# Two-layer model: attention, memory attention, gated feed-forward, RWKV and convolution branches

A Trainium2 kernel in Tile, and a series of changes to it. Each change is traced through the code, then its result is given.

The kernel carries 512 tokens of width 1024 through attention, attention over a memory, a gated feed-forward layer and a second layer that merges an RWKV, a convolution and a pooling branch. Every product with a streamed weight is three matmuls over operands split into a high and a low float32r part, summed in one PSUM bank by `mm3`. Weights stream in the order of the list `units`: `w_load` fetches a raw tile, `w_conv` splits it into the `wh`/`wl` ring or, for an index in `spare_units`, into a spare tile, and `w_take` hands the weights out strictly by count. Side work such as the transposes and the RWKV recurrence is written as generators, which `tick` advances between the matmuls of the main stream. Tile gives out the buffers of each tag and places the semaphores between engines.

## The inputs

The reference program's inputs, by name, type and shape:

~~~text
x: float32 [1, 512, 1024]
mem: float32 [1, 256, 1024]
ln_g: float32 [1, 3, 1024]
ln_b: float32 [1, 3, 1024]
mix_wo: float32 [1, 1024, 1024]
sb_win: float32 [1, 1024, 3072]
fox_win: float32 [0, 1024, 3088]
fox_bf: float32 [0, 16]
ml_win: float32 [0, 1024, 3080]
ml_bi: float32 [0, 4]
ml_bf: float32 [0, 4]
gla_win: float32 [0, 1024, 3088]
gla_wa2: float32 [0, 16, 512]
gla_ba: float32 [0, 512]
gla_norm_g: float32 [0, 256]
xa_wq: float32 [1, 1024, 1024]
xa_wkv: float32 [1, 1024, 2048]
xa_wo: float32 [1, 1024, 1024]
ffn_up: float32 [1, 1024, 5632]
ffn_conv: float32 [1, 3, 1, 5632]
ffn_conv_b: float32 [1, 5632]
ffn_down: float32 [1, 2816, 1024]
pre_norm_w_2: float32 [1, 1024]
post_norm_w_2: float32 [1, 1024]
w_in_2: float32 [1, 1024, 8320]
mu_shift_2: float32 [1, 2176]
rwkv_w0_2: float32 [1, 512]
rwkv_w_up_2: float32 [1, 64, 512]
rwkv_a0_2: float32 [1, 512]
rwkv_a_up_2: float32 [1, 64, 512]
rwkv_k_k_2: float32 [1, 512]
rwkv_k_a_2: float32 [1, 512]
rwkv_r_k_2: float32 [1, 8, 64]
rwkv_gn_w_2: float32 [1, 512]
rwkv_gn_b_2: float32 [1, 512]
vres_down_2: float32 [0, 1024, 32]
vres_mu_2: float32 [0, 32]
vres_v0_2: float32 [0, 512]
vres_up_2: float32 [0, 32, 512]
conv_w_2: float32 [1, 3, 512]
pool_w_2: float32 [1, 4, 128, 128]
pool_scale_2: float32 [1, 512]
w_branch_2: float32 [1, 3, 512, 1024]
w_out_2: float32 [1, 1024, 1024]
~~~

## The kernel

This version passes the check below. Parts that the changes do not touch are left out, as marked.

~~~python
import math
import functools
from contextlib import ExitStack
import concourse.bass as bass
import concourse.tile as tile
from concourse import mybir
from concourse._compat import with_exitstack
from concourse.masks import make_identity
F32 = mybir.dt.float32
F32R = mybir.dt.float32r
I32 = mybir.dt.int32
AF = mybir.ActivationFunctionType
ALU = mybir.AluOpType
PSUM = bass.MemoryType.PSUM
P = 128
S = 512
D = 1024
KC = D // P
NT = S // P
M = 256
HD = 64
CH = 64
NCH = S // CH
NPAIR = 8
FF = 2816
NF = FF // P
ALPHA = 2.0 ** 0.25
LN_EPS = 1e-5
RMS_EPS = 1e-6
MAGIC = 0x5F3759DF
COLS = {}
_at = 0
for _n, _w in (("ffw0", 2 * NF), ("ffw1", 2 * NF), ("ffw2", 2 * NF), ("ffb", 2 * NF), ("mu", 17), ("w0", 4), ("a0", 4),
               ("k_k", 4), ("k_a", 4), ("r_k", 4), ("gn_w", 4), ("gn_b", 4), ("cw0", 4), ("cw1", 4), ("cw2", 4),
               ("pool_scale", 4), ("inv", 16)):
    COLS[_n] = _at
    _at += _w
C0 = float(math.exp(-0.5))
GN_EPS = 64e-5
def f32(ap):
    return ap.bitcast(F32)
class Split:
    def __init__(self, hi, lo):
        self.hi, self.lo = hi, lo
WAIT = {
    "quant": 1550, "turn": 4, "sn0": 1, "sn1": 4, "sn2": 5, "sn3": 3, "st0": 5, "st1": 4, "st2": 5, "st3": 4,
    "gate": 4, "p1": 2, "p2": 5, "p3": 4, "p4": 3, "ac": 2, "tk": 2, "inv": 1, "invn": 2, "pw0": 4, "pw1": 4,
    "pw2": 6, "pw3": 7, "mx": 4, "ysp": 1, "gl": 1, "xc": 10, "x1": 1, "x2": 2, "x3": 2, "so": 2, "mp": 2, "pp": 1,
    "ss": 2, "us": 3, "ye": 4, "yo": 3, "yt": 1, "at0": 1, "at1": 1, "at2": 1, "at3": 1, "at4": 1,
    "at5": 2, "mh0": 2, "mh1": 3, "mh2": 1, "mh3": 2, "mh4": 1, "mix": 2, "as7": 2, "qa": 1650, "as": 1,
}
@with_exitstack
def model_kernel(ctx: ExitStack, tc: tile.TileContext, a: dict, out: bass.AP, dbg: dict):
    nc = tc.nc
    stop = dbg.get("stop")
    V, G, A, T = nc.vector, nc.gpsimd, nc.scalar, nc.tensor
    ctx.enter_context(tc.manual_schedule())
    const = ctx.enter_context(tc.tile_pool(name="const", bufs=1))
    wp = ctx.enter_context(tc.tile_pool(name="wp", bufs=1))
    big = ctx.enter_context(tc.tile_pool(name="big", bufs=1))
    sm = ctx.enter_context(tc.tile_pool(name="sm", bufs=1))
    psp = ctx.enter_context(tc.tile_pool(name="psp", bufs=1, space=PSUM))
    ALLS = slice(None)
    tok = lambda t: slice(t * P, (t + 1) * P)
    rows = lambda c: slice(32 * c, 32 * c + 32)
    hrow = lambda e: slice(HD * e, HD * e + HD)
    c3 = lambda x: x.rearrange("p (c t) -> p c t", t=CH)
    def bank(tag, name, shape=None):
        return psp.tile(shape or [P, S], F32, tag=tag, bufs={"g": 3, "a": 2, "b": 2, "c": 1}[tag], name=name)
    def bigt(name, shape, dt=F32R):
        return big.tile(shape, dt, tag="B", bufs=5, name=name)
    def big_split(name, shape):
        return Split(bigt(name + "h", shape), bigt(name + "l", shape))
    def sub(s, *idx):
        return Split(s.hi[idx], s.lo[idx])
    units = []
# ... lines 77 to 79 left out
    RAW, CONV = 2, 4
    raw_of = [lambda: wp.tile([P, 1024], F32, tag="wr", bufs=RAW, name="wr")]
    ahead, lo_ring = [3], [V]
    def w_load():
        i = loaded[0]
        if i >= len(units) or i >= conved[0] + RAW * len(raw_of):
            return False
        raws[i] = raw_of[i % len(raw_of)]()
        u = units[i]
        nc.sync.dma_start(raws[i] if len(u.shape) == 2 else raws[i].rearrange("p (k m) -> p k m", m=M), u)
        loaded[0] += 1
        return True
    def w_conv():
# ... lines 93 to 102 left out
        else:
            w = Split(wp.tile([P, 1024], F32R, tag="wh", bufs=CONV, name="wh"),
                      wp.tile([P, 1024], F32R, tag="wl", bufs=CONV, name="wl"))
# ... lines 106 to 112 left out
        return True
    def w_take():
        i = taken[0]
        taken[0] += 1
        while i not in ready:
            w_load()
            if not w_conv():
                assert i in ready, "no room for the weights"
        return ready.pop(i)
    def w_done(n=1):
        freed[0] += n
    def pump():
        w_load()
        if conved[0] < taken[0] + ahead[0]:
            w_conv()
        w_load()
    def view(w, k, n):
        return Split(w.hi.rearrange("p (k n) -> p k n", k=k, n=n), w.lo.rearrange("p (k n) -> p k n", k=k, n=n))
    back = []
    clock = [0]
    wait = dict(WAIT, **dbg.get("wait", {}))
    quant = [wait["qa"]]
    def tick():
        for b in list(back):
# ... lines 137 to 144 left out
    def drain():
        while back:
            tick()
    def until(done):
        while not done():
            tick()
    def beside(gen, wait=0):
        back.append([gen, wait])
    def together(*gens):
        left = [[g, 0] for g in gens]
# ... lines 155 to 165 left out
    def mm(ps, l, r, start, stop):
        T.matmul(ps, l, r, start=start, stop=stop)
        clock[0] += max(r.shape[-1], 256) / 2.4
        if clock[0] >= quant[0]:
            clock[0] = 0
            return True
        return False
    def mm3(ps, pairs, start=True, stop=True, ticks=True):
        n = len(pairs)
        for z in range(3):
            for j, (l, r) in enumerate(pairs):
                due = mm(ps, (l.hi, l.hi, l.lo)[z], (r.hi, r.lo, r.hi)[z], start=start and z == 0 and j == 0,
                         stop=stop and z == 2 and j == n - 1)
                if due and ticks:
                    tick()
    def split_from(ps, hi, lo):
        A.copy(hi, ps)
        V.tensor_tensor(lo, ps, f32(hi), ALU.subtract)
    def split_to(x, hi, lo, eng=G):
        A.copy(hi, x)
        eng.tensor_tensor(lo, x, f32(hi), ALU.subtract)
        return Split(hi, lo)
    def gemm_T(ps, w, x, t0=0, t1=S):
        wv = view(w, KC, P)
        mm3(ps, [(sub(wv, ALLS, k), sub(x, ALLS, k, slice(t0, t1))) for k in range(KC)])
    def chunk(x, n=S, tag="g"):
        ps = bank(tag, "ps_chunk")
        gemm_T(ps[:, 0:n], w_take(), x, 0, n)
        w_done()
        return ps
    def chunks_by_halves(tags, x):
        pss = [bank(t, "ps_lead") for t in tags]
        ws = [w_take() for _ in tags]
        for ps, w in zip(pss, ws):
            gemm_T(ps[:, 0:256], w, x, 0, 256)
        def rest(ps, w):
            until(lambda: len(turned) == NT)
            gemm_T(ps[:, 256:S], w, x, 256, S)
            w_done()
            return ps
        return [functools.partial(rest, ps, w) for ps, w in zip(pss, ws)]
    def rsqrt(v, eps, fill=()):
        fill = list(fill)
        n = v.shape[1]
        new = lambda name: sm.tile([P, n], F32, tag=f"rs{n}", bufs=12, name=name)
        ve, nv, y, t = new("rs_v"), new("rs_n"), new("rs_y"), new("rs_t")
        V.tensor_scalar(ve, v, eps, None, ALU.add)
        V.tensor_scalar(nv, v, eps, -0.5, ALU.add, ALU.mult)
        V.tensor_scalar(y.bitcast(I32), ve.bitcast(I32), -0.5, float(MAGIC), ALU.mult, ALU.add)
        for _ in range(3):
            if n == 1:
                V.scalar_tensor_tensor(t, y, nv, y, ALU.mult, ALU.mult)
            else:
                V.tensor_tensor(t, y, y, ALU.mult)
                V.tensor_tensor(t, t, nv, ALU.mult)
            if fill:
                fill.pop(0)()
            V.scalar_tensor_tensor(y, t, 1.5, y, ALU.add, ALU.mult)
            if fill:
                fill.pop(0)()
        while fill:
            fill.pop(0)()
        return y
    def col(name, j=0, n=1):
        o = COLS[name] + j
        return colp[:, o:o + n]
    def row_param(make, src, name):
        t = make(name, [P, D])
        nc.sync.dma_start(t, src.partition_broadcast(P))
        return t
    parts = [(0, 14), (14, 22)]
    KEEP_AT = NF - 2
    POOLS = (3, 2, 1, 0)
    def rows_units(name, *steps):
        for n, cs in steps:
            for c in cs:
                if n:
                    spare_units.add(len(units))
                units.append(a[name][n, c])
    MEM_AT = 6
    for hp in range(NPAIR):
        if hp == MEM_AT:
            for u in range(2):
                spare_units.add(len(units))
                units.append(a["memT"][4 * u:4 * u + 4].rearrange("k p m -> p k m"))
        qk = [a["w_qk"][hp], a["w_qk"][NPAIR + hp]]
        v = lambda g: [a["w_v"][g, 0], a["w_v"][g, 1]]
        units += qk + v(0) if hp == 0 else qk + v((hp + 1) // 2) if hp % 2 and hp < 7 else qk
    units += [a["w_xk"][c] for c in range(8)]
    rows_units("w_o", (0, range(4)), (1, range(4)))
    units += [a["w_xv"][n, c] for n in range(2) for c in range(4)]
    units += [a["w_xq"][c] for c in range(8)]
    rows_units("w_xo", (0, range(3)), (1, range(3)), (0, [3]), (1, [3]))
    for f0, f1 in parts:
        for c in range(f0, f1):
            if c == KEEP_AT:
                rows_units("w_dn", (1, range(f0 // 2, f1 // 2)))
            units += [a["w_ff"][j] for j in (c, NF + c)]
        if f1 == NF:
            rows_units("w_dn", (0, range(f0 // 2, f1 // 2)))
        else:
            units += [a["w_dn"][n, c] for n in range(2) for c in range(f0 // 2, f1 // 2)]
    units += [a["w_in"][16]]
    units += [a["w_in"][4 * n + p] for p in (0, 1) for n in range(3)]
    units += [a["w_in"][c + i] for i in range(4) for c in (21, 25, 17, 29)]
    merge_units = lambda n: [u for d in range(0, 8, 2)
                             for u in (a["w_in"][41 + 8 * n + d], a["w_br"][n, d // 2], a["w_in"][42 + 8 * n + d])]
    units += merge_units(1)
    units += [a["w_in"][4 * n + p] for p in (2, 3) for n in range(3)]
    units += [a["w_in"][c + i] for i in POOLS for c in (33, 37)]
    units += [a["w_in"][12 + p] for p in (0, 1)]
    units += merge_units(2)
    units += [a["w_in"][12 + p] for p in (2, 3)]
    units += [a["w_in"][41 + d] for d in range(KC)] + [a["w_br"][0, d] for d in range(4)]
    rows_units("w_out", (1, range(4)), (0, range(4)))
    xT = big_split("xT", [P, KC, S])
    yT = big_split("yT", [P, NPAIR, S])
    x_raw = {}
    at_ctx = ExitStack()
    at = at_ctx.enter_context(tc.tile_pool(name="at", bufs=1))
    def att(tag, bufs, name, shape=None, dt=F32):
        return at.tile(shape or [P, S], dt, tag=tag, bufs=bufs, name=name)
    def load_x(k):
        x_raw[k] = att("w", 5, "xr")
        nc.sync.dma_start(x_raw[k], a["xT"][k])
    def conv_x(k):
        xr = x_raw.pop(k)
        A.copy(xT.hi[:, k], xr)
        V.tensor_tensor(xT.lo[:, k], xr, f32(xT.hi[:, k]), ALU.subtract)
    om = const.tile([P, 17], F32, name="om")
    oka = const.tile([P, 4], F32, name="oka")
    bd1 = const.tile([P, 2, HD], F32, name="bd1")
    bd1r = const.tile([P, 2, HD], F32R, name="bd1r")
    wup = const.tile([P, 512], F32, name="wup")
    def small_constants():
        V.tensor_scalar(om, col("mu", 0, 17), -1.0, 1.0, ALU.mult, ALU.add)
        V.tensor_scalar(oka, col("k_a", 0, 4), -1.0, 1.0, ALU.mult, ALU.add)
        nc.sync.dma_start(wup[0:64], a["w_up"])
        nc.sync.dma_start(wup[64:128], a["a_up"])
        G.memset(bd1, 0.0)
        for e in range(2):
            G.memset(bd1[hrow(e), e], 1.0)
        G.tensor_copy(bd1r, bd1)
    raw2 = [wp.tile([P, 1024], F32, tag="wr", bufs=RAW, name="wr") for _ in range(2)]
    first = [Split(wp.tile([P, 1024], F32R, tag="wh", bufs=CONV, name="wh"),
                   wp.tile([P, 1024], F32R, tag="wl", bufs=CONV, name="wl")) for _ in range(2)]
    def first_load(c, o):
        nc.sync.dma_start(raw2[c][:, o], units[c][:, o])
    def first_conv(c, o):
        A.copy(first[c].hi[:, o], raw2[c][:, o])
        V.tensor_tensor(first[c].lo[:, o], raw2[c][:, o], f32(first[c].hi[:, o]), ALU.subtract)
    FIRST = [(0, slice(0, 256)), 0, (1, slice(0, 256)), 1, (0, slice(256, 1024)), 2, (1, slice(256, 1024)), 3, 4, 5, 6, 7]
# ... lines 318 to 330 left out
    colp = const.tile([P, a["cols"].shape[1]], F32, name="colp")
    nc.sync.dma_start(colp, a["cols"])
    ident = const.tile([P, P], F32, name="ident")
    make_identity(nc, ident)
    masks = at.tile([P, 3, S], F32, name="masks")
# ... lines 336 to 339 left out
    def qk_tile(name):
        return att("qk", 7, name, dt=F32R)
    k_lo = [at.tile([P, S], F32R, name=f"kl{e}") for e in range(2)]
# ... lines 343 to 381 left out
        def scores(ps, e, i, o):
            n = (i + 1) * P
            for z, part in enumerate((k[e].hi, k[e].lo)):
                T.matmul(ps[:, o:o + n], q[e][:, tok(i)], part[:, 0:n], start=z == 0, stop=z == 1)
# ... lines 386 to 397 left out
        def group(parts):
            ps = bank("b", "ps_t", [P, 4, P])
            s = Split(att("wth", 5, "wth", dt=F32R), att("wtl", 5, "wtl", dt=F32R))
            for n, (e, i, j) in enumerate(parts):
                src, o = w[e, i]
                T.transpose(ps[:, n], src[:, o + j * P:o + (j + 1) * P], ident)
                wT.setdefault((e, j), (s, n))
            split_from(ps.rearrange("p a b -> p (a b)"), s.hi, s.lo)
# ... lines 406 to 452 left out
    for hp in range(NPAIR):
# ... lines 454 to 476 left out
        if hp < NPAIR - 1:
            drain()
        beside(attention(hp, q, k, vs[hp // 2]), wait["as"] if hp < NPAIR - 1 else wait["as7"])
    small_constants()
    quant[0] = wait["quant"]
    kT = bigt("kT", [P, 2, KC, M])
    kT = Split(kT[:, 0], kT[:, 1])
# ... lines 484 to 490 left out
    def dump(tiles):
        for k, t in enumerate(tiles):
            nc.sync.dma_start(out[k], t)
# ... lines 494 to 502 left out
    def half(t, n):
        return hres[:, t, n * 512:(n + 1) * 512]
    def row_stats(t, n):
        if n == 0:
            stats[t] = sm.tile([P, 2, 6], F32, tag="bn", bufs=4, name="bn")
        V.bn_stats(stats[t][:, n], half(t, n))
    def add_residual(ps, t, n, scale=ALPHA):
        if scale is None:
            V.tensor_tensor(half(t, n), half(t, n), ps, ALU.add)
        else:
            V.scalar_tensor_tensor(half(t, n), half(t, n), scale, ps, ALU.mult, ALU.add)
    def moments(t):
        mv = sm.tile([P, 2], F32, tag="mv", bufs=4, name="mv")
        V.bn_aggr(mv, stats[t])
        return mv
    def layer_norm(pool, t, g, b):
        mv = moments(t)
        tmp = pool.tile([P, D], F32, tag="lnt", bufs=1, name="lnt")
        def centred(o):
            o = slice(o, o + 256)
            V.scalar_tensor_tensor(tmp[:, o], hres[:, t, o], mv[:, 0:1], g[:, o], ALU.subtract, ALU.mult)
        rs = rsqrt(mv[:, 1:2], LN_EPS, [functools.partial(centred, o) for o in range(0, D, 256)])
        for n in range(2):
            cs = slice(512 * n, 512 * n + 512)
            V.scalar_tensor_tensor(half(t, n), tmp[:, cs], rs, b[:, cs], ALU.mult, ALU.add)
    def to_T(src, hT, t, c, diag=None):
        ps = bank("b", "ps_hT", [P, 4, P])
        for k in range(4):
# ... lines 531 to 537 left out
    PLAN = [((0, 1), 0, 0, 8), ((0,), 1, 0, 8), ((1,), 1, 0, 8)] + [((t,), n, 0, 8) for t in (2, 3) for n in range(2)]
    PLAN2 = [((0, 1), 0, 0, 8), ((2,), 0, 0, 8)] + [((t,), 1, 0, 8) for t in range(3)] + [((3,), n, 0, 8) for n in range(2)]
    def gemm_rows(x, finish, room, plan=PLAN, kept=()):
        ws = {}
        if room:
            spare.extend(room)
            ahead[0] = 4
        else:
            ws.update(kept)
        pss = {}
        for step in plan:
            if callable(step):
                step()
                continue
            ts, n, k0, k1 = step
            for k in range(k0, k1):
                if (n, k // 2) not in ws:
                    ws[n, k // 2] = view(w_take(), 2, 512)
                for t in ts:
                    if k == 0:
                        pss[t, n] = bank("g", "ps_rows")
                    mm3(pss[t, n], [(sub(x(k), ALLS, tok(t)), sub(ws[n, k // 2], ALLS, k % 2))], start=k == 0, stop=k == 7)
                if k % 2 and n == 0 and ts[-1] == 3:
                    w_done()
            if len(ws) == 8:
                lo_ring[0] = G
            if k1 == 8:
                for t in ts:
                    finish(t, n, pss.pop((t, n)))
        ahead[0], lo_ring[0] = 3, V
    def run_ahead(room):
        spare.extend(room)
        ahead[0] = 8
    def kept_units():
        return {(1, k): view(w_take(), 2, 512) for k in range(4)}
    def spare_in(h, l):
        h, l = (x.rearrange("p a b -> p (a b)").rearrange("p (u n) -> p u n", n=1024) for x in (h, l))
        return [Split(h[:, i], l[:, i]) for i in range(4)]
    turned = set()
    def turn(src, hT, t, diag=None):
        for c in range(2):
            to_T(src, hT(), t, c, diag)
            if c == 0:
                yield
        turned.add(t)
    xa_ctx = ExitStack()
    xa = xa_ctx.enter_context(tc.tile_pool(name="xa", bufs=1))
    def four(name, shape, dt=F32):
        return xa.tile(shape, dt, tag="four", bufs=2, name=name)
    gb1, gb = [], []
    xa_big = lambda name: xa.tile([P, KC, S], F32R, tag="hT", bufs=2, name=name)
    hT = Split(xa_big("h1Th"), xa_big("h1Tl"))
    def finish_norm(pool, gb, hT):
        def finish(t, n, ps):
            add_residual(ps, t, n)
            row_stats(t, n)
            if n == 1:
                layer_norm(pool, t, *gb)
                beside(turn(hres[:, t], hT, t), wait["turn"])
        return finish
    def eight(name, shape):
        return xa.tile(shape, F32R, tag="eight", bufs=2, name=name)
    gemm_rows(lambda k: sub(yT, ALLS, k), finish_norm(xa, gb1, lambda: hT),
              spare_in(eight("wxh", [P, 8, 512]), eight("wxl", [P, 8, 512])),
              PLAN2[:2] + [lambda: gb1.extend(row_param(four, a[n][0], n) for n in ("ln_g", "ln_b"))] + PLAN2[2:])
    vm = eight("vm", [P, 2, 2, D])
    vm = Split(vm[:, 0], vm[:, 1])
    for n in range(2):
        ws = [view(w_take(), 2, 512) for _ in range(4)]
        pss = [bank(t, "ps_v2") for t in ("gg", "gc")[n]]
        for k in range(KC):
            for m in range(2):
                mm3(pss[m], [(sub(memT, ALLS, k, tok(m)), sub(ws[k // 2], ALLS, k % 2))], start=k == 0, stop=k == KC - 1)
            if k % 2:
                w_done()
        for m in range(2):
            d = (ALLS, m, slice(n * 512, (n + 1) * 512))
            split_from(pss[m], vm.hi[d], vm.lo[d])
    if stop == "h1":
        dump([hres[:, t] for t in range(NT)])
        xa_ctx.close()
        return
    qT = big_split("qT", [P, KC, S])
    oT, attended = {}, set()
    def memory_head(h):
        pT = Split(four("pTh", [P, 2, S], F32R), four("pTl", [P, 2, S], F32R))
        prs = []
        for t0 in (0, 2):
# ... lines 626 to 629 left out
            mx, nm, sums, ri = (sm.tile([P, 2], F32, tag=n, bufs=4, name=n) for n in ("mx", "nm", "sums", "ri"))
            V.reduce_max(mx, ps, mybir.AxisListType.X)
            V.tensor_scalar(nm, mx, -1.0 / 16, None, ALU.mult)
            e = xa.tile([P, 2, M], F32, tag="e", bufs=2, name="e")
# ... lines 634 to 657 left out
    def in_turn(gens, n):
        for i in range(n):
            while len(gens) == i:
                yield
            yield from gens[i]
            yield wait["mh4"]
# ... lines 664 to 666 left out
    for c in range(KC):
        ps = chunk(hT)
        split_from(ps, qT.hi[:, c], qT.lo[:, c])
        if c % 2:
            heads.append(memory_head(c // 2))
            if c == 1:
                beside(in_turn(heads, 4))
    def after_heads():
        drain()
        gb.extend(row_param(four, a[n][1], n) for n in ("ln_g", "ln_b"))
    room = spare_in(xa_big("wxh"), xa_big("wxl"))
    h2 = {}
    def h2T():
        if not h2:
            h2["t"] = big_split("h2T", [P, KC, S])
        return h2["t"]
    def oT_of(k):
        until(lambda: k in attended)
        return oT[k]
    gemm_rows(oT_of, finish_norm(xa, gb, h2T), room,
              [((0, 1), 0, 0, 6), ((0,), 1, 0, 6), after_heads, ((0, 1), 0, 6, 8), ((0,), 1, 6, 8)] + PLAN[2:])
    hT = h2T()
    if stop == "h2":
        dump([hres[:, t] for t in range(NT)])
        xa_ctx.close()
        return
    xa_ctx.close()
    ff_ctx = ExitStack()
    ff = ff_ctx.enter_context(tc.tile_pool(name="ff", bufs=1))
    ff_row = lambda n, s: ff.tile(s, F32, name=n)
    ln_g, ln_b = (row_param(ff_row, a[n][2], n) for n in ("ln_g", "ln_b"))
    pre = row_param(ff_row, a["pre_w"][0], "pre")
    dram = ctx.enter_context(tc.tile_pool(name="dram", bufs=1, space=bass.MemoryType.DRAM))
    x2 = dram.tile([NT, P, D], F32, name="x2")
    h3 = {}
    def h3T():
        if not h3:
            h3["t"] = big_split("h3T", [P, KC, S])
        return h3["t"]
    gv = {}
    gv_big = {}
    def conv(j, ps):
        cw = lambda r: col(f"ffw{r}", j)
        c = ff.tile([P, S], F32, tag="c", bufs=6, name="c")
        A.activation(c, ps, AF.Identity, scale=cw(2), bias=col("ffb", j))
        for r in (1, 0):
            V.scalar_tensor_tensor(c[:, 2 - r:S], ps[:, 0:S - 2 + r], cw(r), c[:, 2 - r:S], ALU.mult, ALU.add)
        return c
    def gated(f, cg, cv):
        end = f == NF - 1
        A.activation(cg, cg, AF.Gelu_apprx_tanh)
        (V if end else G).tensor_tensor(cv, cg, cv, ALU.mult)
        yield wait["gl" if end else "gate"]
        if f < 8:
            if f % 4 == 0:
                gv_big[f // 4] = bigt("gvb", [P, 4, 2, S])
            g = gv_big[f // 4][:, f % 4]
        else:
            g = ff.tile([P, 2, S], F32R, tag="gv", bufs=8, name="gv")
# ... lines 726 to 728 left out
    for pi, (f0, f1) in enumerate(parts):
# ... lines 730 to 740 left out
        def gated_of(f):
            until(lambda: f in gv)
            return gv[f]
        def finish_down(t, n, ps):
            add_residual(ps, t, n, None if last else ALPHA)
            if last:
                row_stats(t, n)
                if n == 1:
                    layer_norm(ff, t, ln_g, ln_b)
                    if stop != "x2":
                        beside(second_in(t, *second_norm(t)), wait[f"sn{t}"])
        def second_norm(t):
            nc.sync.dma_start(x2[t], hres[:, t])
            ms = sm.tile([P, 2], F32, tag="ms2", bufs=4, name="ms")
            hp = ff.tile([P, D], F32, tag="hp", bufs=2, name="hp")
            for n in range(2):
                cs = slice(512 * n, 512 * n + 512)
                sq = ff.tile([P, 512], F32, tag="sq", bufs=2, name="sq")
                A.activation(sq, half(t, n), AF.Square, accum_out=ms[:, n:n + 1])
                G.tensor_tensor(hp[:, cs], half(t, n), pre[:, cs], ALU.mult)
            return ms, hp
        def second_in(t, ms, hp):
            ms2 = sm.tile([P, 1], F32, tag="ms", bufs=4, name="ms2")
# ... lines 764 to 768 left out
            else:
                diag = ff.tile([P, P], F32, tag="diag", bufs=1, name="diag")
                V.tensor_scalar(diag, ident, nx, None, ALU.mult)
            yield wait[f"st{t}"]
            yield from turn(hp, h3T, t, diag)
        if last:
            turned.clear()
            gemm_rows(lambda k: gated_of(f0 + k), finish_down, (), kept=kept)
        else:
            for n in range(2):
                pss = [bank(t, "ps_d") for t in ("aabb" if n == 0 else "gggc")]
                for f in range(f0, f1):
                    if (f - f0) % 2 == 0:
                        w = view(w_take(), 2, 512)
                    for t in range(NT):
                        mm3(pss[t], [(sub(gated_of(f), ALLS, tok(t)), sub(w, ALLS, (f - f0) % 2))], start=f == f0, stop=f == f1 - 1)
                    if (f - f0) % 2:
                        w_done()
                for t in range(NT):
                    finish_down(t, n, pss[t])
    if stop == "x2":
        dump([hres[:, t] for t in range(NT)])
        ff_ctx.close()
        return
    until(lambda: {0, 1} <= turned)
    hT = h3T()
    lead = chunks_by_halves("ggga", hT)
    until(lambda: len(turned) == NT)
    drain()
    ff_ctx.close()
    b2 = ctx.enter_context(tc.tile_pool(name="b2", bufs=1))
    def slot(name, shape=None, dt=F32):
        return b2.tile(shape or [P, S], dt, tag="p", bufs=20, name=name)
    def temp(name, shape=None, dt=F32):
        return b2.tile(shape or [P, S], dt, tag="e", bufs=6, name=name)
    def double(name):
        return b2.tile([P, NT, 4, CH], F32, tag="d", bufs=2, name=name)
    def quad(name, shape, dt=F32):
        return b2.tile(shape, dt, tag="q4", bufs=3, name=name)
    reset = b2.tile([P, NCH, CH], F32, name="reset")
    G.memset(reset, 1.0)
    G.memset(reset[:, :, 0:1], 0.0)
    tri = b2.tile([P, 2, CH], F32, name="tri")
    id64 = b2.tile([P, CH], F32, name="id64")
# ... lines 813 to 819 left out
    def proj_in():
        return lead.pop(0)() if lead else chunk(hT)
    def shifted(j, name, make):
        ps = proj_in()
        s = make(name)
        A.activation(s, ps, AF.Identity, scale=om[:, j:j + 1])
        V.scalar_tensor_tensor(s[:, 1:S], ps[:, 0:S - 1], col("mu", j), s[:, 1:S], ALU.mult, ALU.add)
        return s
    def silu(x, name, ps=False, make=temp):
        sg = make(name + "_s")
        A.activation(sg, x, AF.Sigmoid)
        (V if ps else G).tensor_tensor(sg, x, sg, ALU.mult)
        return sg
# ... lines 833 to 836 left out
    wa = b2.tile([P, S], F32, name="wa")
    pc = b2.tile([P, NB2, NCH, 1], F32, name="pc")
    rkv, bvs, keep = {}, {}, {}
    ycur, zss, ysplit, normed = {}, {}, set(), set()
    kr = lambda h: slice(CH * h, CH * h + CH)
    ur = lambda h: slice(CH * (1 - h), CH * (1 - h) + CH)
    sts = ar[:, :, 0].rearrange("p q (g d) -> p q g d", d=CH)
    def rwkv_pair(p, ab, abd, a21):
        r, k, v = rkv.pop(p)
        q = p % NB2
        sg, ai = slot("sg"), slot("ai")
        for z, (o, b) in enumerate(((sg, "w0"), (ai, "a0"))):
            ps = bank("b", "ps_wa")
            T.matmul(ps, wup[hrow(z), tok(p)], wa[hrow(z)], start=True, stop=True)
            A.activation(o, ps, AF.Sigmoid, bias=col(b, p))
        sq = slot("sq")
        A.activation(sq, k, AF.Square, scale=col("k_k", p))
        cs = slot("cs")
        V.tensor_tensor_scan(cs, reset.rearrange("p c t -> p (c t)"), sg, 0.0, ALU.mult, ALU.add)
        yield wait["p1"]
        ps = bank("b", "ps_ss")
        for t in range(NT):
            T.matmul(ps[:, 2 * t:2 * t + 2], sq[:, tok(t)], bd1[:, :, 0], start=True, stop=True)
        ss = sm.tile([P, 8], F32, tag="ss", bufs=2, name="ss")
        V.tensor_scalar(ss, ps[:, 0:8], 1e-24, None, ALU.max)
        ri = rsqrt(ss, 0.0)
        rb = slot("rb", [P, 8, HD])
        A.copy(rb, ri.unsqueeze(2).to_broadcast([P, 8, HD]))
        km = slot("km")
        A.activation(km, ai, AF.Identity, scale=col("k_a", p), bias=oka[:, p:p + 1])
        G.tensor_tensor(km, k, km, ALU.mult)
        dec = b2.tile([P, NCH, CH + 1], F32, tag="dec", bufs=1, name="dec")
        G.memset(dec[:, :, 0:1], 1.0)
        A.activation(dec[:, :, 1:CH + 1], c3(cs), AF.Exp, scale=-C0)
        inv = slot("inv")
        A.activation(inv, cs, AF.Exp, scale=C0)
        yield wait["p2"]
        ps = bank("b", "ps_ri")
        for t in range(NT):
            T.transpose(ps[:, tok(t)], rb[:, 2 * t:2 * t + 2].rearrange("p a b -> p (a b)"), ident)
        kk = slot("kk")
        V.scalar_tensor_tensor(kk, k, col("k_k", p), ps, ALU.mult, ALU.mult)
        rk = slot("rk")
        V.scalar_tensor_tensor(rk, r, col("r_k", p), km, ALU.mult, ALU.mult)
        rk = split_to(rk, slot("rkh", dt=F32R), slot("rkl", dt=F32R), V)
        G.tensor_copy(pc[:, q], dec[:, :, CH:CH + 1])
        V.tensor_tensor(c3(ar[:, q, 0]), c3(kk), dec[:, :, 0:CH], ALU.mult)
        G.tensor_tensor(c3(ar[:, q, 1]), c3(r), dec[:, :, 1:CH + 1], ALU.mult)
        yield wait["p3"]
        ps = bank("b", "ps_rk")
        for part in (rk.hi, rk.lo):
            T.matmul(ps, bd1r.rearrange("p a b -> p (a b)"), part, start=part is rk.hi, stop=part is rk.lo)
        bv = slot("bv")
        V.tensor_tensor(bv, ps, v, ALU.mult)
        bvs[p] = bv
        th = lambda x: x.rearrange("p (t h i) -> p t h i", t=NT, h=2)
        bt, kb = slot("bt"), double("kb")
        V.scalar_tensor_tensor(bt, kk, -1.0, ai, ALU.mult, ALU.mult)
        V.tensor_tensor(kb[:, :, 1:3], th(bt), th(inv), ALU.mult)
        G.tensor_tensor(kb[:, :, 0::3], th(km), th(inv), ALU.mult)
        kbh = double("kbh")
        by_chunk = lambda x: x.rearrange("p t (h z) i -> p (t h) (z i)", h=2)
        for o, eng in ((0, V), (4, G)):
            eng.tensor_tensor(by_chunk(kbh)[:, o:o + 4], by_chunk(kb)[:, o:o + 4],
                              pc[:, q, o:o + 4].to_broadcast([P, 4, P]), ALU.mult)
        yield wait["p4"]
        def tokens(src):
            ps = bank("b", "ps_tok", [P, 4, P])
            for t in range(NT):
                T.transpose(ps[:, t], src[:, tok(t)], ident)
            return ps
        ps = tokens(v)
        for h in range(2):
            A.copy(vu[kr(h), h::2, q], ps[kr(h)])
        aa, arr = ([slot(n, [P, NCH, CH]) for _ in range(2)] for n in ("aa", "arr"))
        for o in (0, 4):
            yield wait["tk"]
            pss = [bank("a", "ps_ac", [P, 4, 2, CH]) for _ in range(2)]
            for g in range(o, o + 4):
                for e in range(2):
                    T.matmul(pss[e][:, g - o], by_chunk(kb)[hrow(e), g], ar[hrow(e), q, :, CH * g:CH * g + CH],
                             start=True, stop=True)
            for e in range(2):
                for n, d in ((0, aa), (1, arr)):
                    V.tensor_tensor(d[e][:, o:o + 4], pss[e][:, :, n], tri[:, n:n + 1].to_broadcast([P, 4, CH]), ALU.mult)
        for e in range(2):
            for h in range(2):
                for c in range(2):
                    nc.sync.dma_start(abd[q, e, :, h, c].rearrange("t j i -> j t i"),
# ... lines 926 to 928 left out
        nc.sync.dma_start(ab[q0:q0 + 32], abd[q].rearrange("e t h c j i -> (e t h c) j i"))
        yield wait["ac"]
        at_ = slot("at", [P, NT, P])
        A.copy(at_, tokens(ar[:, q, 0]))
        yield wait["tk"]
        kbt = []
        for h in range(2):
            ps = tokens(kbh.rearrange("p t z i -> p (t z i)")[:, 512 * h:512 * h + 512])
            kbt.append(slot("kbt", [P, 4, P]))
            A.copy(kbt[h], ps)
            yield wait["tk"]
        ps = bank("c", "ps_av", [P, NT, 2, CH])
        for t in range(NT):
            for e in range(2):
                for h in range(2):
# ... lines 944 to 948 left out
    def rwkv_steps(b):
        pairs = (2 * b, 2 * b + 1)
        ab = quad("ab", [64, 32, 32])
        abd = dram.tile([NB2, 2, NT, 2, 2, 32, 32], F32, name=f"abd{b}")
        xtd = dram.tile([NB2, 2, NT, 4, 32, 32], F32, name=f"xtd{b}")
        a21 = slot("a21", [P, NB2, 8, 32])
        def prepared(p):
            while p not in rkv:
                yield
            if p % 2:
                yield wait["pp"]
            yield from rwkv_pair(p, ab, abd, a21)
        yield from together(*[prepared(p) for p in pairs])
# ... lines 962 to 966 left out
        for j in range(31):
            n = 31 - j
            tm = b2.tile([64, 256], F32, tag="tm", bufs=1, name="tm")[:, 0:(j + 1) * n].rearrange("p (c i) -> p c i", i=n)
            V.tensor_tensor(tm, ab[:, j:j + 1, j + 1:32].to_broadcast([64, j + 1, n]),
                            xt[:, 0:j + 1, j:j + 1].to_broadcast([64, j + 1, n]), ALU.mult)
            V.tensor_tensor(xt[:, 0:j + 1, j + 1:32], xt[:, 0:j + 1, j + 1:32], tm, ALU.add)
            if j % wait["invn"] == wait["invn"] - 1:
                yield wait["inv"]
        lo_ring[0] = V
        xc = quad("xc", [P, 16, CH])
        G.memset(xc[:, :, 0:32], 0.0)
        nc.sync.dma_start(xtd.rearrange("q e t c j i -> (q e t c) j i"), xt)
        for c in range(4):
            nc.sync.dma_start(xc[rows(c), :, 32 * (c % 2):32 * (c % 2) + 32],
                              xtd[:, :, :, c].rearrange("q e t j i -> j (q e t) i"))
        yield wait["xc"]
        xn, t1 = slot("xn", [P, 16, 32]), slot("t1", [P, 16, 32])
        V.transpose(xn, xc[:, :, 0:32])
        yield wait["x1"]
        def blocks(l, r, of, to):
            ps = bank("b", "ps_x", [P, 16, 32])
            for n in range(16):
                for h in range(2):
                    T.matmul(ps[rows(2 * h + to), n], l[rows(2 * h + of), n], r[rows(2 * h + of), n], start=True, stop=True)
            return ps
        ps = blocks(a21.rearrange("p q n i -> p (q n) i"), xn, 0, 1)
        A.copy(t1[rows(1)], ps[rows(1)])
        V.tensor_copy(t1[rows(3)], ps[rows(3)])
        yield wait["x2"]
        ps = blocks(t1, xc[:, :, 32:64], 1, 0)
        A.copy(xc[rows(0), :, 32:64], ps[rows(0)])
        V.tensor_copy(xc[rows(2), :, 32:64], ps[rows(2)])
        yield wait["x3"]
        w1, mt = {}, {}
        def chunk_solve(p):
# ... lines 1002 to 1033 left out
        def chunk_adds(p):
            kbt = keep[p][2]
            q = p % NB2
            ps = bank("c", "ps_n", [P, NCH, CH])
            for g in range(NCH - 1):
                for e in range(2):
                    T.matmul(ps[hrow(e), g], kbt[g // 4][:, g % 4, hrow(e)], vu[:, g, q, hrow(e)],
                             start=g == 0, stop=g == NCH - 2)
            A.copy(sts[:, q, 0:NCH - 1], ps[:, 0:NCH - 1])
        for p in pairs:
            chunk_solve(p)
            yield wait["so"]
        for p in pairs:
            chunk_maps(p)
            chunk_adds(p)
            yield wait["mp"]
        for g in range(1, NCH - 1):
            ps = bank("c", "ps_st", [P, NB2, CH])
# ... lines 1052 to 1070 left out
        mv = sm.tile([P, 2, 2, NT, 2], F32, tag="gmv", bufs=2, name="gmv")
        for e in range(2):
            for q in range(2):
                for t in range(NT):
                    bs = sm.tile([P, 6], F32, tag="gbs", bufs=4, name="gbs")
# ... lines 1076 to 1080 left out
        va = sm.tile([P, 2, 2, NT], F32, tag="gva", bufs=2, name="gva")
# ... lines 1082 to 1086 left out
        yield wait["ye"]
        for q, p in enumerate(pairs):
            ps = bank("b", "ps_yT")
            for t in range(NT):
                T.transpose(ps[:, tok(t)], yt[:, q, t].rearrange("p e d -> p (e d)"), ident)
            V.scalar_tensor_tensor(bvs[p], ps, col("gn_w", p), bvs[p], ALU.mult, ALU.add)
            normed.add(p)
# ... lines 1094 to 1096 left out
    def new_y(name):
        ysplit.clear()
        ycur["t"] = bigt(name, [P, 2, 4, S])
    def y_split(i, x):
        yield wait["ysp"]
        split_to(x, ycur["t"][:, 0, i], ycur["t"][:, 1, i])
        ysplit.add(i)
    def rwkv_out(p):
        while p not in zss:
            yield
        o = temp("yo")
        V.scalar_tensor_tensor(o, bvs[p], col("gn_b", p), zss.pop(p), ALU.add, ALU.mult)
        yield wait["yo"]
        ya[p] = split_to(o, slot("yah", dt=F32R), slot("yal", dt=F32R))
    def short_conv(i):
        ps = proj_in()
# ... lines 1113 to 1124 left out
        beside(y_split(i, y), 1)
    def pool(i, pw):
        x = temp("pu")
        A.copy(x, proj_in())
        pooled = {}
        beside(pool_window(i, x, pooled))
        zs = silu(proj_in(), "pz", ps=True)
        beside(pool_mix(i, pw, pooled, zs), wait["mix"])
    def pool_window(i, x, pooled):
        win = 2 << i
# ... lines 1135 to 1146 left out
    def pool_mix(i, pw, pooled, zs):
        while not pooled:
            yield
        yield wait["mx"]
        ps = bank("b", "ps_mix")
        mm3(ps, [(sub(pw, ALLS, i), pooled["h"])], ticks=False)
        V.scalar_tensor_tensor(zs, ps, col("pool_scale", i), zs, ALU.mult, ALU.mult)
        yield from y_split(i, zs)
    def gate(g):
        A.activation(g, proj_in(), AF.Sigmoid)
        return g
    def merge(n):
        if "t" not in mT:
            mT["t"] = bigt("merged", [P, KC, S], F32)
        merged = mT["t"]
        y = [sub(Split(ycur["t"][:, 0], ycur["t"][:, 1]), ALLS, i) for i in range(4)] if n else ya
        for d in range(KC):
            g = gate(temp("gate")) if n else gates[:, d]
            if d % 2 == 0:
                w = w_take()
            wv = Split(*[x.rearrange("p (c k n) -> p c k n", c=2, k=4) for x in (w.hi, w.lo)])
            if n:
                until(lambda: len(ysplit) == 4)
            ps = bank("g", "ps_br")
            mm3(ps, [(sub(wv, ALLS, d % 2, k), y[k]) for k in range(4)])
            if d % 2:
                w_done()
            if n == 1:
                V.tensor_tensor(merged[:, d], ps, g, ALU.mult)
            else:
                V.tensor_tensor(g, ps, g, ALU.mult)
                G.tensor_tensor(merged[:, d], merged[:, d], g, ALU.add)
            if n == 0 and d > 1:
                fin(d - 2)
        if n == 0:
            fin(KC - 2)
            fin(KC - 1)
# ... lines 1184 to 1189 left out
    def rwkv_all():
        for b in range(2):
            yield from rwkv_steps(b)
    def rwkv_in(b):
        for p in (2 * b, 2 * b + 1):
            rkv[p] = tuple(shifted(4 * n + p, "rkv"[n], slot) for n in range(3))
    beside(rwkv_all())
    rwkv_in(0)
    new_y("yb")
    for i in range(4):
        short_conv(i)
    merge(1)
    rwkv_in(1)
    pw_raw = temp("pw_raw", [P, 4, P])
# ... lines 1204 to 1206 left out
    new_y("yp")
    for i in POOLS:
        pool(i, pw)
    for p in range(4):
        if p == 2:
            merge(2)
        z = shifted(12 + p, "z", temp)
        zss[p] = silu(z, "z", make=slot)
        if p < 2:
            until(lambda: p in normed)
            beside(rwkv_out(p), 2)
    gates = bigt("gates", [P, KC, S], F32)
    for d in range(KC):
        gate(gates[:, d])
    drain()
    if stop == "ya":
# ... lines 1223 to 1228 left out
    def fin(d):
        m = mT["t"][:, d]
        mg[d] = Split(mgh[:, d], slot("mgl", dt=F32R))
        A.copy(mg[d].hi, m)
        V.tensor_tensor(mg[d].lo, m, f32(mg[d].hi), ALU.subtract)
# ... lines 1234 to 1240 left out
    def load_xr():
        for t in range(NT):
            xr[t] = [slot("xr") for _ in range(2)]
            for z in range(2):
                nc.sync.dma_start(xr[t][z], x2[t][:, 512 * z:512 * z + 512])
    def finish_out(t, n, ps):
        cs = slice(512 * n, 512 * n + 512)
        if n == 0:
            stats[t] = sm.tile([P, 2, 6], F32, tag="bn", bufs=4, name="bn")
        V.bn_stats(stats[t][:, n], ps)
        if n == 1:
            mv = moments(t)
            ms = sm.tile([P, 1], F32, tag="ms", bufs=4, name="ms")
            V.scalar_tensor_tensor(ms, mv[:, 0:1], mv[:, 0:1], mv[:, 1:2], ALU.mult, ALU.add)
        o = oh[t, n] = temp("oh")
        def scaled(z):
            z = slice(z, z + 512 // (1 + n))
            V.tensor_tensor(o[:, z], ps[:, z], post[:, cs][:, z], ALU.mult)
# ... lines 1259 to 1268 left out
def pack(inputs):
# ... lines 1270 to 1272 left out
    def cols(w):
        k, n = w.shape
        return w.reshape(k // P, P, n // P, P).transpose(2, 1, 0, 3).reshape(n // P, P, k)
    def rows(w, n, kc):
        k, m = w.shape
        return w.reshape(k // (P * kc), kc, P, m // n, n).transpose(3, 0, 2, 1, 4).reshape(m // n, k // (P * kc), P, kc * n)
    def tok(x):
        return x.T.reshape(x.shape[1] // P, P, x.shape[0])
    x, mem = i["x"][0], i["mem"][0]
# ... lines 1282 to 1312 left out
def build(nc, arrays, out_shape, dbg):
    args = {n: nc.dram_tensor(f"in_{n}_dram", v.shape, mybir.dt.from_np(v.dtype), kind="ExternalInput").ap()
            for n, v in arrays.items()}
    out = nc.dram_tensor("out_0_dram", out_shape, F32, kind="ExternalOutput").ap()
    with tile.TileContext(nc) as tc:
        model_kernel(tc, args, out, dbg)
def kernel(**inputs):
    import concourse.bacc as _bacc
    from concourse.bass_utils import run_bass_kernel_spmd as _run
    nc = _bacc.Bacc("TRN2", target_bir_lowering=False, num_devices=1)
    arrays = pack(inputs)
    build(nc, arrays, (1, S, D), {})
    r = _run(nc, [{f"in_{n}_dram": v for n, v in arrays.items()}], core_ids=[0])
    return r.results[0]["out_0_dram"]
~~~

## The check

Each version is built for the chip and then run in the instruction-level simulator with its race detector on. The run must end, and the outputs must be finite and agree with the reference within bounds. A version can fail by a data race (a PSUM bank conflict among them), a semaphore race, a deadlock, NaN or inf, wrong values, a read of memory that it has not written, or a refusal by the build. The simulator fills memory that was never written with NaN and refuses most reads of bytes that still belong to an earlier tile. Tile gives a tile its slot at its first write; tiles of one tag take their slots in the order in which the code first writes them, while other ready work may be reordered; a deadlock over slots is found when the kernel is built.

## Change 1, to the kernel above

~~~diff
--- before.py
+++ after.py
@@ -43,7 +43,7 @@
     def __init__(self, hi, lo):
         self.hi, self.lo = hi, lo
 WAIT = {
-    "quant": 1550, "turn": 4, "sn0": 1, "sn1": 4, "sn2": 5, "sn3": 3, "st0": 5, "st1": 4, "st2": 5, "st3": 4,
+    "quant": 1550, "turn1": 9, "turn2": 6, "sn0": 1, "sn1": 4, "sn2": 3, "sn3": 3, "st0": 5, "st1": 4, "st2": 5, "st3": 4,
     "gate": 4, "p1": 2, "p2": 5, "p3": 4, "p4": 3, "ac": 2, "tk": 2, "inv": 1, "invn": 2, "pw0": 4, "pw1": 4,
     "pw2": 6, "pw3": 7, "mx": 4, "ysp": 1, "gl": 1, "xc": 10, "x1": 1, "x2": 2, "x3": 2, "so": 2, "mp": 2, "pp": 1,
     "ss": 2, "us": 3, "ye": 4, "yo": 3, "yt": 1, "at0": 1, "at1": 1, "at2": 1, "at3": 1, "at4": 1,
@@ -559,12 +559,10 @@
                     mm3(pss[t, n], [(sub(x(k), ALLS, tok(t)), sub(ws[n, k // 2], ALLS, k % 2))], start=k == 0, stop=k == 7)
                 if k % 2 and n == 0 and ts[-1] == 3:
                     w_done()
-            if len(ws) == 8:
-                lo_ring[0] = G
             if k1 == 8:
                 for t in ts:
                     finish(t, n, pss.pop((t, n)))
-        ahead[0], lo_ring[0] = 3, V
+        ahead[0] = 3
     def run_ahead(room):
         spare.extend(room)
         ahead[0] = 8
@@ -587,27 +585,28 @@
     gb1, gb = [], []
     xa_big = lambda name: xa.tile([P, KC, S], F32R, tag="hT", bufs=2, name=name)
     hT = Split(xa_big("h1Th"), xa_big("h1Tl"))
-    def finish_norm(pool, gb, hT):
+    def finish_norm(pool, gb, hT, turn_wait):
         def finish(t, n, ps):
             add_residual(ps, t, n)
             row_stats(t, n)
             if n == 1:
                 layer_norm(pool, t, *gb)
-                beside(turn(hres[:, t], hT, t), wait["turn"])
+                beside(turn(hres[:, t], hT, t), wait[turn_wait])
         return finish
     def eight(name, shape):
         return xa.tile(shape, F32R, tag="eight", bufs=2, name=name)
-    gemm_rows(lambda k: sub(yT, ALLS, k), finish_norm(xa, gb1, lambda: hT),
+    gemm_rows(lambda k: sub(yT, ALLS, k), finish_norm(xa, gb1, lambda: hT, "turn1"),
               spare_in(eight("wxh", [P, 8, 512]), eight("wxl", [P, 8, 512])),
               PLAN2[:2] + [lambda: gb1.extend(row_param(four, a[n][0], n) for n in ("ln_g", "ln_b"))] + PLAN2[2:])
     vm = eight("vm", [P, 2, 2, D])
     vm = Split(vm[:, 0], vm[:, 1])
     for n in range(2):
-        ws = [view(w_take(), 2, 512) for _ in range(4)]
         pss = [bank(t, "ps_v2") for t in ("gg", "gc")[n]]
         for k in range(KC):
+            if k % 2 == 0:
+                w = view(w_take(), 2, 512)
             for m in range(2):
-                mm3(pss[m], [(sub(memT, ALLS, k, tok(m)), sub(ws[k // 2], ALLS, k % 2))], start=k == 0, stop=k == KC - 1)
+                mm3(pss[m], [(sub(memT, ALLS, k, tok(m)), sub(w, ALLS, k % 2))], start=k == 0, stop=k == KC - 1)
             if k % 2:
                 w_done()
         for m in range(2):
@@ -683,7 +682,7 @@
     def oT_of(k):
         until(lambda: k in attended)
         return oT[k]
-    gemm_rows(oT_of, finish_norm(xa, gb, h2T), room,
+    gemm_rows(oT_of, finish_norm(xa, gb, h2T, "turn2"), room,
               [((0, 1), 0, 0, 6), ((0,), 1, 0, 6), after_heads, ((0, 1), 0, 6, 8), ((0,), 1, 6, 8)] + PLAN[2:])
     hT = h2T()
     if stop == "h2":
@@ -911,7 +910,7 @@
         aa, arr = ([slot(n, [P, NCH, CH]) for _ in range(2)] for n in ("aa", "arr"))
         for o in (0, 4):
             yield wait["tk"]
-            pss = [bank("a", "ps_ac", [P, 4, 2, CH]) for _ in range(2)]
+            pss = [bank("b", "ps_ac", [P, 4, 2, CH]) for _ in range(2)]
             for g in range(o, o + 4):
                 for e in range(2):
                     T.matmul(pss[e][:, g - o], by_chunk(kb)[hrow(e), g], ar[hrow(e), q, :, CH * g:CH * g + CH],
~~~

The change splits the `turn` wait in two, shortens `sn2`, drops the `lo_ring` switch in `gemm_rows`, takes the `vm` weights one at a time and moves `ps_ac` to tag `"b"`. Two things are to be checked: whether the two `"b"` banks serve `ps_ac` and every interleaved user without a cyclic wait, and whether each `w_done` in the `vm` loop frees only a weight already read.

`ps_ac` is 4·2·64 = 512 fp32, one 2 KiB bank, so `pss` takes both "b" banks. The claim, eight direct `T.matmul` calls and V's four masks stand between two yields, and none of them calls `tick`. The other printed "b" tiles of this phase, `ps_wa`, `ps_ss`, `ps_ri`, `ps_rk`, `ps_tok`, `ps_x`, `ps_yT` and `ps_mix` (under `ticks=False`), are also filled and read within one step. Whichever generator resumes, the reads that free one of these banks are already coded, so no claim among them waits for a read that its partner has still to reach.

`units` lists `a["w_xv"][n, c]` with four `c` inside each `n`, and the loop takes one weight at k = 0, 2, 4 and 6. Weight `k // 2` serves k and k + 1 for two `m`, twelve matmuls, and `w_done()` follows the odd k. Each call therefore frees one weight behind its last matmul.

`finish_norm` looks up `"turn1"` and `"turn2"`, both present in `WAIT`, and a wait shifts a step without changing what it computes.

Verdict: it passes the check.

Result: the version passed the check.

## Change 2, on top of change 1

~~~diff
--- before.py
+++ after.py
@@ -910,7 +910,7 @@
         aa, arr = ([slot(n, [P, NCH, CH]) for _ in range(2)] for n in ("aa", "arr"))
         for o in (0, 4):
             yield wait["tk"]
-            pss = [bank("b", "ps_ac", [P, 4, 2, CH]) for _ in range(2)]
+            pss = [bank("a", "ps_ac", [P, 4, 2, CH]) for _ in range(2)]
             for g in range(o, o + 4):
                 for e in range(2):
                     T.matmul(pss[e][:, g - o], by_chunk(kb)[hrow(e), g], ar[hrow(e), q, :, CH * g:CH * g + CH],
@@ -936,7 +936,7 @@
             kbt.append(slot("kbt", [P, 4, P]))
             A.copy(kbt[h], ps)
             yield wait["tk"]
-        ps = bank("c", "ps_av", [P, NT, 2, CH])
+        ps = bank("a", "ps_av", [P, NT, 2, CH])
         for t in range(NT):
             for e in range(2):
                 for h in range(2):
@@ -1206,9 +1206,8 @@
     new_y("yp")
     for i in POOLS:
         pool(i, pw)
+    merge(2)
     for p in range(4):
-        if p == 2:
-            merge(2)
         z = shifted(12 + p, "z", temp)
         zss[p] = silu(z, "z", make=slot)
         if p < 2:
~~~

The change moves `ps_ac` and `ps_av` to bank tag `"a"` and calls `merge(2)` before the loop over `z` instead of inside it. Two things are to be checked: whether the two `"a"` banks are released in time for every `ps_ac` and `ps_av` of both pairs, and whether the order of `w_take` calls around `merge(2)` still matches the order of `units`.

In each pass over `o`, `pss` claims both "a" banks, eight `T.matmul` calls fill them and V's four masks read them before the next yield. `ps_av` is 4·2·64 = 512 fp32, one bank, claimed after the masks of its pair. The "a" bank of `ps_lead` holds v of pair 0, which `shifted` reads before `rkv[0]` exists. The retag changes where a product sits, not its value.

`units` still lists `w_in[12]` and `w_in[13]`, then `merge_units(2)`, then `w_in[14]` and `w_in[15]`. `w_take` goes by count, and the four lead weights are long used. `merge(2)` now takes first: its gate for d = 0 gets `w_in[12]` where `w_in[57]` belongs, `w = w_take()` gets `w_in[13]` in place of `w_br[2, 0]`, and the gate for d = 1 gets `w_in[57]`. All twelve takes are shifted by two.

The loop then gives `w_br[2, 3]` to z of p = 0 and `w_in[64]` to p = 1. Every unit fills the same [P, 1024] tile and the sixteen takes add up, so nothing stops the run; `merged` and two of the `zss` are computed from foreign weights.

Verdict: it gives wrong values.

Result: the version gave wrong values.

~~~text
output 0 (1, 512, 1024): relative error 6.607e-01 (under 2e-2 is asked for); farthest at (0, 231, 404): 2.781071662902832 for -3.00789737701416
~~~

## Change 3, on top of change 1

~~~diff
--- before.py
+++ after.py
@@ -43,7 +43,7 @@
     def __init__(self, hi, lo):
         self.hi, self.lo = hi, lo
 WAIT = {
-    "quant": 1550, "turn1": 9, "turn2": 6, "sn0": 1, "sn1": 4, "sn2": 3, "sn3": 3, "st0": 5, "st1": 4, "st2": 5, "st3": 4,
+    "quant": 1550, "turn1": 6, "turn2": 6, "sn0": 1, "sn1": 4, "sn2": 3, "sn3": 3, "st0": 5, "st1": 4, "st2": 5, "st3": 4,
     "gate": 4, "p1": 2, "p2": 5, "p3": 4, "p4": 3, "ac": 2, "tk": 2, "inv": 1, "invn": 2, "pw0": 4, "pw1": 4,
     "pw2": 6, "pw3": 7, "mx": 4, "ysp": 1, "gl": 1, "xc": 10, "x1": 1, "x2": 2, "x3": 2, "so": 2, "mp": 2, "pp": 1,
     "ss": 2, "us": 3, "ye": 4, "yo": 3, "yt": 1, "at0": 1, "at1": 1, "at2": 1, "at3": 1, "at4": 1,
@@ -193,17 +193,18 @@
         gemm_T(ps[:, 0:n], w_take(), x, 0, n)
         w_done()
         return ps
-    def chunks_by_halves(tags, x):
+    def chunks_by_halves(tags, x, spares=0):
         pss = [bank(t, "ps_lead") for t in tags]
         ws = [w_take() for _ in tags]
         for ps, w in zip(pss, ws):
             gemm_T(ps[:, 0:256], w, x, 0, 256)
-        def rest(ps, w):
+        def rest(ps, w, ring):
             until(lambda: len(turned) == NT)
             gemm_T(ps[:, 256:S], w, x, 256, S)
-            w_done()
+            if ring:
+                w_done()
             return ps
-        return [functools.partial(rest, ps, w) for ps, w in zip(pss, ws)]
+        return [functools.partial(rest, ps, w, i >= spares) for i, (ps, w) in enumerate(zip(pss, ws))]
     def rsqrt(v, eps, fill=()):
         fill = list(fill)
         n = v.shape[1]
@@ -265,8 +266,9 @@
             rows_units("w_dn", (0, range(f0 // 2, f1 // 2)))
         else:
             units += [a["w_dn"][n, c] for n in range(2) for c in range(f0 // 2, f1 // 2)]
-    units += [a["w_in"][16]]
-    units += [a["w_in"][4 * n + p] for p in (0, 1) for n in range(3)]
+    rows_of_in = [a["w_in"][16]] + [a["w_in"][4 * n + p] for p in (0, 1) for n in range(3)]
+    spare_units.update(range(len(units), len(units) + 1))
+    units += rows_of_in
     units += [a["w_in"][c + i] for i in range(4) for c in (21, 25, 17, 29)]
     merge_units = lambda n: [u for d in range(0, 8, 2)
                              for u in (a["w_in"][41 + 8 * n + d], a["w_br"][n, d // 2], a["w_in"][42 + 8 * n + d])]
@@ -754,7 +756,7 @@
             hp = ff.tile([P, D], F32, tag="hp", bufs=2, name="hp")
             for n in range(2):
                 cs = slice(512 * n, 512 * n + 512)
-                sq = ff.tile([P, 512], F32, tag="sq", bufs=2, name="sq")
+                sq = ff.tile([P, 512], F32, tag="sq", bufs=1, name="sq")
                 A.activation(sq, half(t, n), AF.Square, accum_out=ms[:, n:n + 1])
                 G.tensor_tensor(hp[:, cs], half(t, n), pre[:, cs], ALU.mult)
             return ms, hp
@@ -772,6 +774,8 @@
             yield from turn(hp, h3T, t, diag)
         if last:
             turned.clear()
+            lead_w = ff.tile([P, 2, 1024], F32R, name="lead_w")
+            spare.append(Split(lead_w[:, 0], lead_w[:, 1]))
             gemm_rows(lambda k: gated_of(f0 + k), finish_down, (), kept=kept)
         else:
             for n in range(2):
@@ -791,7 +795,7 @@
         return
     until(lambda: {0, 1} <= turned)
     hT = h3T()
-    lead = chunks_by_halves("ggga", hT)
+    lead = chunks_by_halves("gggaa", hT, 1)
     until(lambda: len(turned) == NT)
     drain()
     ff_ctx.close()
@@ -910,7 +914,7 @@
         aa, arr = ([slot(n, [P, NCH, CH]) for _ in range(2)] for n in ("aa", "arr"))
         for o in (0, 4):
             yield wait["tk"]
-            pss = [bank("b", "ps_ac", [P, 4, 2, CH]) for _ in range(2)]
+            pss = [bank("a", "ps_ac", [P, 4, 2, CH]) for _ in range(2)]
             for g in range(o, o + 4):
                 for e in range(2):
                     T.matmul(pss[e][:, g - o], by_chunk(kb)[hrow(e), g], ar[hrow(e), q, :, CH * g:CH * g + CH],
~~~

The change starts five lead chunks, keeps the first weight in `lead_w` from pool `ff`, gives `sq` one buffer, returns `ps_ac` to `"a"` and lowers `turn1`. Two things are to be checked: whether `lead_w` keeps its bytes until `rest` has read it, given `ff_ctx.close()`, and whether `w_done` is called for exactly the lead weights that occupy the `wh`/`wl` ring.

`rest` for `w_in[16]` is coded when `proj_in` pops it, after `ff_ctx.close()`. Tile's release of a tile depends on all its accessors, so these 24 matmuls keep the bytes of `lead_w`, and a `b2` tile placed over them waits. The matmuls need `lead_w`, the finished `h3T` and a `ps_lead` bank held since the first half. They need nothing from `b2`, so no circle forms. The printed `ff` tiles sum to 78.5 KiB per partition; `big` takes 80 and `wp` 40 of the 208 KiB that the Trainium skill's page "SBUF — State Buffer" calls usable, which leaves 9.5 KiB for `const`, `sm` and tiles not printed.

`spare_units` marks one index, `w_in[16]`, the first lead weight. The other four fill the `wh`/`wl` ring, `CONV` being 4, after the four `w_dn` weights of n = 0 were freed at t = 3. With `spares` at 1, `i >= spares` is false for i = 0 and true for 1 to 4: four `w_done` calls for four ring weights.

The second "a" bank holds r of pair 1, popped right after `rkv[0]`. Pair 0 reaches `ps_ac` only after waits of 2 + 5 + 4 + 3 + 2 ticks, while the 24 half-width matmuls of that `rest` give at most two ticks at a `quant` of 1550.

Verdict: it passes the check.

Result: the version passed the check.

## Change 4, on top of change 3

~~~diff
--- before.py
+++ after.py
@@ -43,8 +43,8 @@
     def __init__(self, hi, lo):
         self.hi, self.lo = hi, lo
 WAIT = {
-    "quant": 1550, "turn1": 6, "turn2": 6, "sn0": 1, "sn1": 4, "sn2": 3, "sn3": 3, "st0": 5, "st1": 4, "st2": 5, "st3": 4,
-    "gate": 4, "p1": 2, "p2": 5, "p3": 4, "p4": 3, "ac": 2, "tk": 2, "inv": 1, "invn": 2, "pw0": 4, "pw1": 4,
+    "quant": 1550, "turn1": 7, "turn2": 6, "sn0": 1, "sn1": 4, "sn2": 5, "sn3": 3, "st0": 5, "st1": 4, "st2": 5, "st3": 4,
+    "gate": 4, "p1": 2, "p2": 5, "p3": 6, "p4": 3, "ac": 2, "tk": 2, "inv": 1, "invn": 2, "pw0": 4, "pw1": 4,
     "pw2": 6, "pw3": 7, "mx": 4, "ysp": 1, "gl": 1, "xc": 10, "x1": 1, "x2": 2, "x3": 2, "so": 2, "mp": 2, "pp": 1,
     "ss": 2, "us": 3, "ye": 4, "yo": 3, "yt": 1, "at0": 1, "at1": 1, "at2": 1, "at3": 1, "at4": 1,
     "at5": 2, "mh0": 2, "mh1": 3, "mh2": 1, "mh3": 2, "mh4": 1, "mix": 2, "as7": 2, "qa": 1650, "as": 1,
@@ -275,9 +275,8 @@
     units += merge_units(1)
     units += [a["w_in"][4 * n + p] for p in (2, 3) for n in range(3)]
     units += [a["w_in"][c + i] for i in POOLS for c in (33, 37)]
-    units += [a["w_in"][12 + p] for p in (0, 1)]
     units += merge_units(2)
-    units += [a["w_in"][12 + p] for p in (2, 3)]
+    units += [a["w_in"][12 + p] for p in range(4)]
     units += [a["w_in"][41 + d] for d in range(KC)] + [a["w_br"][0, d] for d in range(4)]
     rows_units("w_out", (1, range(4)), (0, range(4)))
     xT = big_split("xT", [P, KC, S])
@@ -561,6 +560,8 @@
                     mm3(pss[t, n], [(sub(x(k), ALLS, tok(t)), sub(ws[n, k // 2], ALLS, k % 2))], start=k == 0, stop=k == 7)
                 if k % 2 and n == 0 and ts[-1] == 3:
                     w_done()
+            if len(ws) == 8:
+                lo_ring[0] = G
             if k1 == 8:
                 for t in ts:
                     finish(t, n, pss.pop((t, n)))
~~~

The change alters three waits, lists `merge_units(2)` ahead of all four `w_in[12 + p]` units, and sets `lo_ring[0]` to `G` in `gemm_rows` once eight weights are held. Two things are to be checked: whether weights converted while `lo_ring[0]` remains `G` are complete before their matmuls, and whether the order of `units` matches the `w_take` order of the `z` loop and `merge(2)`.

`lo_ring[0]` names the engine for the low half of a weight. `gemm_rows` sets it to `G` at `len(ws) == 8` and ends with `ahead[0] = 3` alone, so in the printed lines `G` stays until `lo_ring[0] = V` in `rwkv_steps`. The raw, high and low tiles all lie in SBUF, which GpSimd reads and writes, and Tile makes each matmul wait for the write of its operand on whichever engine it ran. Those weights are complete.

`units` now runs `merge_units(2)`, which is `w_in[57]`, `w_br[2, 0]`, `w_in[58]`, `w_in[59]` and so on, and then `w_in[12]` to `w_in[15]`. The loop still projects z for p = 0 and 1 before `if p == 2:` calls `merge(2)`. `w_take` goes by count, so z of p = 0 gets `w_in[57]` and p = 1 gets `w_br[2, 0]`. Inside `merge(2)` the first gate gets `w_in[58]` for `w_in[57]`, the first `w` gets `w_in[59]` for `w_br[2, 0]`, and the last `w` and gate get `w_in[12]` and `w_in[13]`.

Every unit is one [P, 1024] tile and the takes total sixteen, so no assertion fires. Two of the `zss` and the whole pooling term of `merged` hold wrong products.

Verdict: it gives wrong values.

Result: the version gave wrong values.

~~~text
output 0 (1, 512, 1024): relative error 6.567e-01 (under 2e-2 is asked for); farthest at (0, 19, 501): 0.9233239889144897 for -4.706144332885742
~~~
